# GLA low-rank gate path: the gate-logit matmul rebuilt on stacked high/low float32r operands

A Trainium2 kernel in raw Bass, reviewed for correctness before it was run.

## The reference

~~~python
import jax, jax.numpy as jnp
from jax import lax
import numpy as np
D_MODEL = 1024
BATCH = 1
SEQ = 512
DEPTH = 2
N_META = 16
EXPAND = 2
D_INNER = EXPAND * D_MODEL
N_A = DEPTH // 2
N_B = DEPTH - N_A
GLA_HEADS = 4
GLA_DK_TOTAL = D_INNER // 2
GLA_HEAD_K = GLA_DK_TOTAL // GLA_HEADS
GLA_HEAD_V = D_INNER // GLA_HEADS
GLA_GATE_RANK = 16
GLA_GATE_NORMALIZER = 16.0
GLA_CHUNK = 16
GLA_IN_COLS = 2 * GLA_DK_TOTAL + D_INNER + GLA_GATE_RANK + D_INNER
FOX_HEADS = 16
FOX_HEAD_DIM = D_INNER // FOX_HEADS
FOX_BLOCK = 128
FOX_IN_COLS = 2 * D_INNER
KV_COLS = 2 * D_INNER + FOX_HEADS
RMS_EPS = 1e-6
NEG_INF = -1e30
kernel_name = "gla_fox_yoco_meta_hybrid"
def rmsnorm(x, g):
    xf = x.astype(jnp.float32)
    y = xf * lax.rsqrt(jnp.mean(xf * xf, axis=-1, keepdims=True) + RMS_EPS)
    return (y * g.astype(jnp.float32)).astype(x.dtype)
def gla_chunked(q, k, v, log_a):
    B, L, H, dk = q.shape
    dv = v.shape[-1]
    n_chunks = L // GLA_CHUNK
    def to_chunks(t):
        return t.reshape(B, n_chunks, GLA_CHUNK, H, t.shape[-1]).transpose(1, 0, 3, 2, 4)
    qc, kc, vc, gc = to_chunks(q), to_chunks(k), to_chunks(v), to_chunks(log_a.astype(jnp.float32))
    causal = jnp.tril(jnp.ones((GLA_CHUNK, GLA_CHUNK), dtype=bool))
    def step(S, inp):
        qn, kn, vn, gn = inp
        b = jnp.cumsum(gn, axis=-2)
        b_last = b[..., -1:, :]
        q_dec = qn * jnp.exp(b)
        k_inv = kn * jnp.exp(-b)
        k_rem = kn * jnp.exp(b_last - b)
        attn = jnp.where(causal, jnp.einsum('bhik,bhjk->bhij', q_dec, k_inv), 0.0)
        o = jnp.einsum('bhij,bhjv->bhiv', attn, vn) + jnp.einsum('bhik,bhkv->bhiv', q_dec, S)
        S = jnp.exp(b_last[..., 0, :])[..., None] * S + jnp.einsum('bhjk,bhjv->bhkv', k_rem, vn)
        return S, o
    S0 = jnp.zeros((B, H, dk, dv), jnp.float32)
    _, o = lax.scan(step, S0, (qc, kc, vc, gc))
    return o.transpose(1, 0, 3, 2, 4).reshape(B, L, H, dv).astype(v.dtype)
def gla_layer(h, norm_g, w_in, w_gate_up, b_gate, head_norm_g, w_out):
    B, L, _ = h.shape
    proj = rmsnorm(h, norm_g) @ w_in
    o1 = GLA_DK_TOTAL
    o2 = 2 * GLA_DK_TOTAL
    o3 = o2 + D_INNER
    o4 = o3 + GLA_GATE_RANK
    q, k, v, g_low, r = jnp.split(proj, [o1, o2, o3, o4], axis=-1)
    log_a = jax.nn.log_sigmoid((g_low @ w_gate_up + b_gate).astype(jnp.float32)) / GLA_GATE_NORMALIZER
    q = q.reshape(B, L, GLA_HEADS, GLA_HEAD_K) * (GLA_HEAD_K ** -0.5)
    k = k.reshape(B, L, GLA_HEADS, GLA_HEAD_K)
    v = v.reshape(B, L, GLA_HEADS, GLA_HEAD_V)
    log_a = log_a.reshape(B, L, GLA_HEADS, GLA_HEAD_K)
    o = gla_chunked(q, k, v, log_a)
    o = rmsnorm(o, head_norm_g).reshape(B, L, D_INNER)
    return h + (o * jax.nn.silu(r)) @ w_out
def fox_shared_kv(h, kv_norm_g, w_kv, b_forget):
    B, L, _ = h.shape
    proj = rmsnorm(h, kv_norm_g) @ w_kv
    k, v, f_logit = jnp.split(proj, [D_INNER, 2 * D_INNER], axis=-1)
    k = k.reshape(B, L, FOX_HEADS, FOX_HEAD_DIM).transpose(0, 2, 1, 3)
    v = v.reshape(B, L, FOX_HEADS, FOX_HEAD_DIM).transpose(0, 2, 1, 3)
    log_f = jax.nn.log_sigmoid((f_logit + b_forget).astype(jnp.float32))
    cum = jnp.cumsum(log_f, axis=1).transpose(0, 2, 1)
    return k, v, cum
def fox_layer(h, norm_g, w_in, w_out, k, v, cum):
    B, L, _ = h.shape
    q, r = jnp.split(rmsnorm(h, norm_g) @ w_in, 2, axis=-1)
    q = q.reshape(B, L, FOX_HEADS, FOX_HEAD_DIM).transpose(0, 2, 1, 3) * (FOX_HEAD_DIM ** -0.5)
    bounds = [0, N_META] + list(range(N_META + FOX_BLOCK, L + 1, FOX_BLOCK))
    outs = []
    for start, end in zip(bounds[:-1], bounds[1:]):
        s = jnp.einsum('bhqd,bhkd->bhqk', q[:, :, start:end], k[:, :, :end]).astype(jnp.float32)
        s = s + cum[:, :, start:end, None] - cum[:, :, None, :end]
        causal = jnp.arange(start, end)[:, None] >= jnp.arange(end)[None, :]
        p = jax.nn.softmax(jnp.where(causal, s, NEG_INF), axis=-1)
        outs.append(jnp.einsum('bhqk,bhkd->bhqd', p.astype(v.dtype), v[:, :, :end]))
    o = jnp.concatenate(outs, axis=2).transpose(0, 2, 1, 3).reshape(B, L, D_INNER)
    return h + (o * jax.nn.silu(r)) @ w_out
def setup_inputs(seed: int = 0) -> dict:
    key = jax.random.key(seed)
    ks = jax.random.split(key, 16)
    f32 = jnp.float32
    nrm = lambda k, shape, scale: jax.random.normal(k, shape, f32) * scale
    return {
        "x": nrm(ks[0], (BATCH, SEQ, D_MODEL), 1.0),
        "meta_tokens": nrm(ks[1], (N_META, D_MODEL), 1.0),
        "norm_g": 1.0 + nrm(ks[2], (DEPTH, D_MODEL), 0.02),
        "gla_w_in": nrm(ks[3], (N_A, D_MODEL, GLA_IN_COLS), D_MODEL ** -0.5),
        "gla_w_gate_up": nrm(ks[4], (N_A, GLA_GATE_RANK, GLA_DK_TOTAL), GLA_GATE_RANK ** -0.5),
        "gla_b_gate": nrm(ks[5], (N_A, GLA_DK_TOTAL), 0.02),
        "gla_head_norm_g": 1.0 + nrm(ks[6], (N_A, GLA_HEAD_V), 0.02),
        "gla_w_out": nrm(ks[7], (N_A, D_INNER, D_MODEL), 0.5 * D_INNER ** -0.5),
        "kv_norm_g": 1.0 + nrm(ks[8], (D_MODEL,), 0.02),
        "fox_w_kv": nrm(ks[9], (D_MODEL, KV_COLS), D_MODEL ** -0.5),
        "fox_b_forget": nrm(ks[10], (FOX_HEADS,), 0.02),
        "fox_w_in": nrm(ks[11], (N_B, D_MODEL, FOX_IN_COLS), D_MODEL ** -0.5),
        "fox_w_out": nrm(ks[12], (N_B, D_INNER, D_MODEL), 0.5 * D_INNER ** -0.5),
        "final_norm_g": 1.0 + nrm(ks[13], (D_MODEL,), 0.02),
    }
def reference(x, meta_tokens, norm_g, gla_w_in, gla_w_gate_up, gla_b_gate, gla_head_norm_g,
              gla_w_out, kv_norm_g, fox_w_kv, fox_b_forget, fox_w_in, fox_w_out, final_norm_g):
    B = x.shape[0]
    meta = jnp.broadcast_to(meta_tokens[None].astype(x.dtype), (B, N_META, D_MODEL))
    h = jnp.concatenate([meta, x], axis=1)
    k_sh = v_sh = cum_sh = None
    for layer in range(DEPTH):
        if layer < N_A:
            h = gla_layer(h, norm_g[layer], gla_w_in[layer], gla_w_gate_up[layer], gla_b_gate[layer],
                          gla_head_norm_g[layer], gla_w_out[layer])
        else:
            if layer == N_A:
                k_sh, v_sh, cum_sh = fox_shared_kv(h, kv_norm_g, fox_w_kv, fox_b_forget)
            j = layer - N_A
            h = fox_layer(h, norm_g[layer], fox_w_in[j], fox_w_out[j], k_sh, v_sh, cum_sh)
    h = rmsnorm(h, final_norm_g)
    return h[:, N_META:]
_drawn_inputs = setup_inputs
def setup_inputs(seed=0):
    import zlib
    import numpy as np
    out = dict(_drawn_inputs(seed))
    spreads = {}
    factors = {'norm_g': 4.274,
     'gla_b_gate': 8.0,
     'gla_head_norm_g': 8.0,
     'kv_norm_g': 8.0,
     'fox_b_forget': 8.0,
     'final_norm_g': 2.746}
    for name, (base, spread) in spreads.items():
        noise = np.random.default_rng([zlib.crc32(name.encode()), seed]).standard_normal(out[name].shape)
        drawn = base * np.exp(spread * noise) if base else spread * noise
        out[name] = __import__('jax').numpy.asarray(drawn.astype(out[name].dtype))
    for name, factor in factors.items():
        out[name] = (out[name] * factor).astype(out[name].dtype)
    return out
~~~

## The kernel before

This version passed the check below.

Parts that the change does not touch are left out, as marked.

~~~python
import concourse.bass as bass
from concourse import mybir
from contextlib import ExitStack
F32 = mybir.dt.float32
F32R = mybir.dt.float32r
I32 = mybir.dt.int32
ALU = mybir.AluOpType
ACT = mybir.ActivationFunctionType
AX = mybir.AxisListType
P = 128
D_MODEL = 1024
D_INNER = 2 * D_MODEL
META = 16
SEQ = 512
T = META + SEQ
HALF = T // 2
KT = D_MODEL // P
BLK = 128
NBLK = SEQ // BLK
BANK = 512
CH = 1024
GLA_HEADS = 4
GLA_DK, GLA_DV = D_INNER // 2 // GLA_HEADS, D_INNER // GLA_HEADS
CT, VT = GLA_DK // P, GLA_DV // P
GLA_Q_SCALE = GLA_DK ** -0.5
GATE_NORM = 16.0
RANK = 16
FOX_HEADS = 16
FOX_Q_SCALE = (D_INNER // FOX_HEADS) ** -0.5
YT = D_INNER // P
EPS = 1e-6
LO_RING, HI_RING = 6, 4
AHEAD = 3
C_IDENT, C_BELOW, C_NEG, C_RESET = 0, 128, 256, 384
C_HEAD = C_RESET + T
C_ONES = C_HEAD + FOX_HEADS
C_ALL = C_ONES + P
G_NORM0, G_KV, G_NORM1, G_FIN, B_GATE, G_HEAD, B_F, V_ALL = 0, 8, 16, 24, 32, 40, 44, 45
OFF_W = [T - BLK * (j + 1) for j in range(NBLK)]
QJ_AT = [0, 400, 672, 816]
QJ_ALL = 832
SC_DIAG = [(6, 272), (5, 0), (6, 0), (7, 0)]
SC_OFF = [(4, 0), (5, 128), (6, 128), (7, 128)]
SC_LAST = (7, 144)
A_DIAG = [1072, 400, 800, 1200]
A_OFF = [0, 528, 928, 1328]
A_LAST = 1344
A_ALL = 1360
KEYS = [META + BLK * (b + 1) for b in range(NBLK)]
SUB_AT = [sum(KEYS[:b]) for b in range(NBLK)]
SUB_ALL = sum(KEYS)
PR_W = [BLK * (b + 2) for b in range(NBLK - 1)] + [T]
PT_AT = [(4, 0), (5, 0), (6, 0), (6, 288), (5, 416)]
PT_Q0 = [0, 96, 224, 352, 480]
AF_AT = [0, 512, 928, 1216, 1376]
AF_ALL = 1408
EXPS = ["qd", "kd", "q32", "k32", "q64", "k64", "kb", "qb", "eb", "qm", "km"]
DIFS = ["32", "64", "128", "end"]
MULS = ["qd", "q32", "q64", "qj3", "qj2", "qj1", "qj0", "qc2", "qc1", "qc0", "qm", "kd", "k32", "k64", "kb", "km"]
ROOTS = ["x", "h0", "h1", "h2", "h3", "x2", "first", "second"]
HS = SEQ // 2
WARM = 12
R_HI, R_MID, R_LO, R_ALL = 0, 32, 64, 64 + META
ROOT_AT, CUM_AT = 272, 432
# ... lines 65 to 74 left out
JOBS = (["LOW"] + [j for h in range(GLA_HEADS) for j in gla_jobs(h)] + [f"W{d}" for d in range(KT)]
        + ["k0", "LOWF", "q0", "v0", "x0", "v1"] + [j for h in range(FOX_HEADS) for j in fox_step(h)] + [f"w{d}" for d in range(KT)])
JOB = {j: n for n, j in enumerate(JOBS)}
PLACE, BEFORE = {}, {}
# ... lines 79 to 91 left out
CHUNKS = ([c for h in range(GLA_HEADS) for c in gla_strips(h)] + [f"W{d}{half}" for d in range(KT) for half in "ab"]
          + ["k0", "q0", "v0", "v1"] + [j for h in range(FOX_HEADS) for j in fox_step(h) if j[0] in "rkqv"]
          + [f"w{d}{half}" for d in range(KT) for half in "ab"])
CHUNK = {c: n for n, c in enumerate(CHUNKS)}
assert [j for j in JOBS if j in CHUNK] == [c for c in CHUNKS if c[0] not in "Ww"]
def span(j):
    return BLK * j, min(BLK, T - BLK * j)
def two(ap):
    return ap.rearrange("p (h n) -> p h n", h=2)
def program(nc, xT, consts, vecs, w_low, w_up, w_all, w_f, out):
    with ExitStack() as c:
        def sb(name, shape, dt=F32, on=c):
            return on.enter_context(nc.sbuf_tensor(name, shape, dt))
        def sem(name):
            return c.enter_context(nc.semaphore(name))
        psum = c.enter_context(nc.psum_tensor("psum", [P, 8 * BANK], F32))
# ... lines 108 to 120 left out
        rtok = sb("rtok", [P, NBLK + 1])
        f_raw = sb("f_raw", [P, KT, RANK])
        f_w = sb("f_w", [P, KT, 48], F32R)
        zeros = sb("zeros", [P, P])
        with ExitStack() as one:
# ... lines 126 to 150 left out
            with ExitStack() as two_:
                low_raw = sb("low_raw", [P, KT, RANK], F32, two_)
                low_w = sb("low_w", [P, KT, 48], F32R, two_)
        with ExitStack() as one:
# ... lines 155 to 169 left out
                    sub = sb("sub", [P, SUB_ALL], F32, three)
                    cum_t = sb("cum_t", [P, NBLK, FOX_HEADS], F32, three)
                    a_hi = sb("a_hi", [P, AF_ALL], F32R, three)
                    a_lo = sb("a_lo", [P, AF_ALL], F32R, three)
                    pr1 = sb("pr1", [P, PR_W[1]], F32, three)
                    top = sb("top", [P, NBLK], F32, three)
                    tot = sb("tot", [P, NBLK], F32, three)
                    inv = sb("inv", [P, NBLK], F32, three)
                    sb("f_rest", [P, 2 * KT * T - 2 * SEQ - 2 * T - 2 * (NBLK + 1) * P - SUB_ALL - NBLK * FOX_HEADS - 2 * AF_ALL - PR_W[1] - 3 * NBLK], F32, three)
                    x2h = sb("x2h", [P, KT, SEQ], F32R, three)
                    x2l = sb("x2l", [P, KT, SEQ], F32R, three)
                    pr = [sb(f"pr{b}", [P, PR_W[b]], F32, three) if b != 1 else pr1 for b in range(NBLK)]
        glow = y[0:48, 12, :]
        up = y[0:48, 13:15, :].rearrange("p a n -> p (a n)")[:, 0:D_INNER // 2]
        fb, f_a, f_t = y[0:FOX_HEADS, 15, :], y[0:FOX_HEADS, 14, :], y[0:FOX_HEADS, 13, :]
        fkf = acc
        gvt2 = (gvt[:], y[:, YT - 1, :])
        fsr, fvt = sq[:, 0, 0:SEQ], sq[:, 1, :]
        z_lo = y_lo[:, :, 0:SEQ]
        ident = cst[:, C_IDENT:C_IDENT + P]
        below = cst[:, C_BELOW:C_BELOW + P].bitcast(I32)
        above = cst[:, C_NEG:C_NEG + P]
        reset = cst[:, C_RESET:C_RESET + T]
        ones = cst[:, C_ONES:C_ONES + P]
        def bank(b, c0=0, c1=BANK, p0=0, p1=P):
            return psum[p0:p1, b * BANK + c0:b * BANK + c1]
        def halves(b, rows=P):
            return psum[0:rows, b * BANK:(b + 2) * BANK].rearrange("p (h n) -> p h n", h=2)[:, :, 0:HALF]
        def slot(job):
            return PLACE[job]
        def joined(b):
            return psum[:, (b + 1) * BANK - BLK:(b + 1) * BANK + T - BLK]
        sums = nc.dram_tensor("sums", (FOX_HEADS, T), F32, kind="Internal").ap()
        x_loaded = [sem(f"x_loaded{k}") for k in range(KT)]
        w_loaded = [sem(f"w_loaded{n}") for n in range(LO_RING)]
        ones_loaded = sem("ones_loaded")
        first_loaded, first_hi, first_lo = (sem(n) for n in ("first_loaded", "first_hi", "first_lo"))
        vec_loaded, low_loaded, cst_loaded, up_loaded, f_loaded, stored = (
            sem(n) for n in ("vec_loaded", "low_loaded", "cst_loaded", "up_loaded", "f_loaded", "stored"))
        hi_made, lo_made = sem("hi_made"), sem("lo_made")
        job_done, half_done, sums_done, score_done, rtok_done, prob_done = (
            sem(n) for n in ("job_done", "half_done", "sums_done", "score_done", "rtok_done", "prob_done"))
        xh_made, xl_made, squared, added, rooted, rstd_made, rtok_made = (
            sem(n) for n in ("xh_made", "xl_made", "squared", "added", "rooted", "rstd_made", "rtok_made"))
        low_hi, low_lo, f_hi_made, f_lo_made, zeroed, stack_zeroed, up_zeroed, glow_copied, glow_made = (
            sem(n) for n in ("low_hi", "low_lo", "f_hi_made", "f_lo_made", "zeroed", "stack_zeroed", "up_zeroed", "glow_copied", "glow_made"))
        q_made, k_made, vt_made, r_made, silu_made, vhi_made, vlo_made = (
            sem(n) for n in ("q_made", "k_made", "vt_made", "r_made", "silu_made", "vhi_made", "vlo_made"))
        g_abs, g_exp, g_ln, g_min, g_log, g_cum, dif_made, exp_made, mul_made = (
            sem(n) for n in ("g_abs", "g_exp", "g_ln", "g_min", "g_log", "g_cum", "dif_made", "exp_made", "mul_made"))
        masked, ghi_made, glo_made, hsq_made, hacc_made, y_made, yn_made, yhi_made, ylo_made = (
            sem(n) for n in ("masked", "ghi_made", "glo_made", "hsq_made", "hacc_made", "y_made", "yn_made", "yhi_made", "ylo_made"))
        h_made, zh_made, zl_made, x2h_made, x2l_made = (sem(n) for n in ("h_made", "zh_made", "zl_made", "x2h_made", "x2l_made"))
        fsq_made, facc_made = sem("fsq_made"), sem("facc_made")
        f_copied, f_sum, f_logit, f_abs, f_exp, f_ln, f_min, f_log, f_cum, cum_done, cum_made, sums_kept, sub_loaded, sub_made, pads = (
            sem(n) for n in ("f_copied", "f_sum", "f_logit", "f_abs", "f_exp", "f_ln", "f_min", "f_log", "f_cum", "cum_done",
                             "cum_made", "sums_kept", "sub_loaded", "sub_made", "pads"))
        kf_made, khi_made, klo_made, qf_made, qhi_made, qlo_made, biased = (
            sem(n) for n in ("kf_made", "khi_made", "klo_made", "qf_made", "qhi_made", "qlo_made", "biased"))
        fvt_made, fvhi_made, fvlo_made, fr_made, fsilu_made = (
            sem(n) for n in ("fvt_made", "fvhi_made", "fvlo_made", "fr_made", "fsilu_made"))
        max_made, prob_made, inv_made, prob_scaled, ahi_made, alo_made, fy_made, zhi_made, zlo_made = (
            sem(n) for n in ("max_made", "prob_made", "inv_made", "prob_scaled", "ahi_made", "alo_made", "fy_made", "zhi_made", "zlo_made"))
        o_made, osq_made, oacc_made, scaled, final_made, tail_done = (
            sem(n) for n in ("o_made", "osq_made", "oacc_made", "scaled", "final_made", "tail_done"))
        def wait_slot(pe, job):
            b = BEFORE[job]
            if b is None:
                return
            kind = b[0]
            if b == "LOW":
                pe.wait_ge(glow_copied, 1)
            elif b == "LOWF":
                pe.wait_ge(f_sum, 1)
            elif kind in "GQKVRXA":
                h, n = int(b[1]), int(b[2])
                if kind == "G":
                    pe.wait_ge(g_abs, 2 * h + n + 1)
                    pe.wait_ge(g_min, 2 * h + n + 1)
                elif kind == "Q":
                    pe.wait_ge(q_made, 2 * h + n + 1)
                elif kind == "K":
                    pe.wait_ge(k_made, 2 * h + n + 1)
                elif kind == "V":
# ... lines 254 to 290 left out
        def _(sp):
            def load(n):
                if n >= LO_RING:
                    wait_chunk_used(sp, n - LO_RING)
                sp.dma_start(raw[:, n % LO_RING, :], w_all[n]).then_inc(w_loaded[n % LO_RING], 16)
            sp.dma_start(vec[:], vecs).then_inc(vec_loaded, 16)
            sp.dma_start(low_raw[:], w_low).then_inc(low_loaded, 16)
            for k in range(KT):
                sp.dma_start(hT[:, k, :], xT[:, k, :]).then_inc(x_loaded[k], 16)
                if k == 0:
                    sp.dma_start(raw[:, 0, 0:CH // 2], w_all[0, :, 0:CH // 2]).then_inc(first_loaded, 16)
                if k == 2:
                    sp.dma_start(raw[:, 0, CH // 2:CH], w_all[0, :, CH // 2:CH]).then_inc(w_loaded[0], 16)
            load(1)
            sp.dma_start(ones, consts[:, C_ONES:C_ALL]).then_inc(ones_loaded, 16)
            load(2)
            sp.dma_start(cst[:, 0:C_ONES], consts[:, 0:C_ONES]).then_inc(cst_loaded, 16)
            load(3)
            sp.wait_ge(up_zeroed, 1)
            sp.dma_start(up[0:RANK, :], w_up).then_inc(up_loaded, 16)
            sp.dma_start(up[32:32 + RANK, :], w_up).then_inc(up_loaded, 16)
            sp.dma_start(f_raw[:], w_f).then_inc(f_loaded, 16)
            def spread_sums(h):
                if h:
                    sp.wait_ge(biased, NBLK * h)
                else:
                    sp.wait_ge(f_cum, 1)
                    sp.dma_start(sums, fb).then_inc(sums_kept, 16)
                    sp.wait_ge(sums_kept, 16)
                for b in range(NBLK):
                    n = KEYS[b]
                    sp.dma_start(sub[:, SUB_AT[b]:SUB_AT[b] + n], sums[h:h + 1, 0:n].to_broadcast([P, n])).then_inc(sub_loaded, 16)
            spread = {CHUNK["v1"] + LO_RING: 0}
            spread.update({CHUNK[f"r{h - 1}"] + LO_RING: h for h in range(1, FOX_HEADS)})
# ... lines 325 to 328 left out
            for half in range(2):
                c0 = half * HS
                for d in range(0, KT, 2):
                    sp.wait_ge(final_made, half * KT + d + 2)
                    sp.dma_start(out[:, d:d + 2, c0:c0 + HS], hT[:, d:d + 2, META + c0:META + c0 + HS]).then_inc(stored, 16)
            sp.wait_ge(stored, 16 * KT)
        @block.gpsimd
        def _(pool):
            pool.wait_ge(cst_loaded, 16)
            for h in range(FOX_HEADS):
                pool.wait_ge(sub_loaded, 16 * NBLK * (h + 1))
                for b in range(NBLK):
                    diag = sub[:, SUB_AT[b] + KEYS[b] - BLK:SUB_AT[b] + KEYS[b]]
                    nc.gpsimd.tensor_tensor(diag, diag, above, ALU.add).then_inc(sub_made, 1)
        @block.scalar
        def _(act):
# ... lines 345 to 353 left out
            def root(name, n_values, half=None):
                n = ROOTS.index(name)
                act.wait_ge(sums_done, n + 1)
                if n:
                    act.wait_ge(rstd_made, n)
                dst = two(sq[:, 0, :]) if half is None else sq[:, 0, half * HS:half * HS + HS]
                src = halves(4) if half is None else bank(4 + half, 0, HS)
                nc.scalar.activation(dst, src, ACT.Sqrt, scale=1.0 / n_values, bias=eps[:]).then_inc(rooted, 1)
            act.wait_ge(vec_loaded, 16)
            act.wait_ge(low_loaded, 16)
            act.wait_ge(zeroed, 2)
            nc.scalar.activation(rtok[:, 0:1], eps[:], ACT.Sqrt)
            act.wait_ge(zeroed, 3)
            nc.scalar.activation(low_w[:, :, 0:RANK], low_raw[:], ACT.Copy).then_inc(low_hi, 1)
            for k in range(KT):
                act.wait_ge(x_loaded[k], 16)
                nc.scalar.activation(xh[:, k, :], hT[:, k, :], ACT.Copy, scale=vec[:, G_NORM0 + k:G_NORM0 + k + 1]).then_inc(xh_made, 1)
                if k == 0:
                    act.wait_ge(first_loaded, 16)
                    nc.scalar.activation(w_hi[:, 0, 0:CH // 2], raw[:, 0, 0:CH // 2], ACT.Copy).then_inc(first_hi, 1)
                if k == 2:
                    act.wait_ge(w_loaded[0], 16)
                    nc.scalar.activation(w_hi[:, 0, CH // 2:CH], raw[:, 0, CH // 2:CH], ACT.Copy).then_inc(hi_made, 1)
            split(1)
            for k in range(KT):
                if k >= 2:
                    act.wait_ge(added, max(1, k - 2))
                nc.scalar.activation(sq[:, k % 2, :], hT[:, k, :], ACT.Square).then_inc(squared, 1)
            done(act, "LOW")
            nc.scalar.activation(two(glow), halves(slot("LOW"), 48), ACT.Copy).then_inc(glow_copied, 1)
            split(2)
            act.wait_ge(zeroed, 2)
            root("x", D_MODEL)
            def gate_abs(h, t):
                done(act, f"G{h}{t}")
                if h:
                    act.wait_ge(mul_made, (h - 1) * len(MULS) + MULS.index("qj0") + 1)
                col = B_GATE + h * CT + t
                nc.scalar.activation(two(s1[:, t, :]), halves(slot(f"G{h}{t}")), ACT.Abs, bias=vec[:, col:col + 1]).then_inc(g_abs, 1)
            def gate_log(h):
                act.wait_ge(g_abs, 2 * h + 2)
                nc.scalar.activation(s1[:], s1[:], ACT.Exp, scale=-1.0).then_inc(g_exp, 1)
                act.wait_ge(g_exp, h + 1)
                nc.scalar.activation(s1[:], s1[:], ACT.Ln, bias=1.0).then_inc(g_ln, 1)
            def dif(h, name):
                act.wait_ge(dif_made, h * len(DIFS) + DIFS.index(name) + 1)
            def gla_value(h, v):
                done(act, f"V{h}{v}")
                if 4 * h + v >= 2:
                    done(act, f"X{h}{v - 2}" if v >= 2 else f"X{h - 1}{v + 2}")
                nc.scalar.activation(two(gvt2[v % 2]), halves(slot(f"V{h}{v}")), ACT.Copy).then_inc(vt_made, 1)
            def decays(h):
                if h:
# ... lines 407 to 431 left out
            def gla_values_hi(h, v):
# ... lines 433 to 438 left out
                if n == 0:
                    act.wait_ge(stack_zeroed, 1)
                for r in (R_HI, R_MID):
                    nc.scalar.activation(gv_hi[r:r + META, NBLK, :], bank(x, 0, P, 0, META), ACT.Copy, scale=rtok[0:META, NBLK:NBLK + 1])
                for b in range(NBLK):
# ... lines 444 to 458 left out
            def gla_scores_hi(h):
# ... lines 460 to 469 left out
                if h == 0:
                    act.wait_ge(stack_zeroed, 2)
                nc.scalar.activation(g_hi[R_LO:R_ALL, A_LAST:A_ALL], bank(7, 144, 160, 0, META), ACT.Copy)
                nc.scalar.activation(g_hi[R_HI:META, A_LAST:A_ALL], bank(7, 144, 160, 0, META), ACT.Copy).then_inc(ghi_made, 1)
            def y_high(h):
                act.wait_ge(yn_made, 2 * h + 2)
# ... lines 476 to 478 left out
            for h in range(GLA_HEADS):
# ... lines 480 to 487 left out
                else:
# ... lines 489 to 494 left out
                    if h == 1:
                        act.wait_ge(f_loaded, 16)
                        act.wait_ge(zeroed, 4)
                        nc.scalar.activation(f_w[:, :, 0:RANK], f_raw[:], ACT.Copy).then_inc(f_hi_made, 1)
                    ahead(f"K{h}0")
                decays(h)
# ... lines 501 to 551 left out
            H = FOX_HEADS
# ... lines 553 to 562 left out
            def fox_value(h):
# ... lines 564 to 566 left out
                else:
                    act.wait_ge(facc_made, KT - 1)
                nc.scalar.activation(two(fvt), halves(slot(f"v{h}")), ACT.Copy).then_inc(fvt_made, 1)
            def fox_values_hi(h):
                x = slot(f"x{h}")
# ... lines 572 to 575 left out
                if h == 0:
                    act.wait_ge(stack_zeroed, 3)
                for r in (R_HI, R_MID):
                    nc.scalar.activation(fv_hi[r:r + META, NBLK, :], bank(x, 0, P, 0, META), ACT.Copy, scale=rtok[0:META, NBLK:NBLK + 1])
# ... lines 580 to 592 left out
            def probs_hi(h):
# ... lines 594 to 598 left out
                if h == 0:
                    act.wait_ge(stack_zeroed, 4)
                nc.scalar.activation(a_hi[R_LO:R_ALL, 1376:1408], bank(5, 416, 448, 0, META), ACT.Copy)
                nc.scalar.activation(a_hi[R_HI:META, 1376:1408], bank(5, 416, 448, 0, META), ACT.Copy).then_inc(ahi_made, 1)
                nc.scalar.activation(a_hi[:, 928:1376], bank(6, 0, 448), ACT.Copy).then_inc(ahi_made, 1)
            def z_high(n0, n1):
# ... lines 605 to 681 left out
        def _(dve):
            def split(n):
# ... lines 684 to 686 left out
                nc.vector.tensor_tensor(w_lo[:, n % LO_RING, :], raw[:, n % LO_RING, :], w_hi[:, n % HI_RING, :].bitcast(F32),
                                        ALU.subtract).then_inc(lo_made, 1)
            def ahead(name):
                split(CHUNK[name] + AHEAD)
            def tt(out, a, b, op, made):
                nc.vector.tensor_tensor(out, a, b, op).then_inc(made, 1)
            def inverse(name, dst):
                n = ROOTS.index(name)
                dve.wait_ge(rooted, n + 1)
                nc.vector.reciprocal(dst, sq[:, 0, :]).then_inc(rstd_made, 1)
            nc.vector.memset(zeros[:], 0.0).then_inc(zeroed, 1)
            nc.vector.memset(eps[:], EPS).then_inc(zeroed, 1)
            nc.vector.memset(low_w[:].rearrange("p k n -> p (k n)").bitcast(F32), 0.0).then_inc(zeroed, 1)
            nc.vector.memset(f_w[:].rearrange("p k n -> p (k n)").bitcast(F32), 0.0).then_inc(zeroed, 1)
            nc.vector.memset(up, 0.0).then_inc(up_zeroed, 1)
            dve.wait_ge(low_hi, 1)
            tt(low_w[:, :, 32:48], low_raw[:], low_w[:, :, 0:RANK].bitcast(F32), ALU.subtract, low_lo)
            dve.wait_ge(vec_loaded, 16)
            for k in range(KT):
                dve.wait_ge(xh_made, k + 1)
                nc.vector.scalar_tensor_tensor(xl[:, k, :], hT[:, k, :], vec[:, G_NORM0 + k:G_NORM0 + k + 1], xh[:, k, :].bitcast(F32),
                                               op0=ALU.mult, op1=ALU.subtract).then_inc(xl_made, 1)
                if k == 0:
                    dve.wait_ge(first_hi, 1)
                    tt(w_lo[:, 0, 0:CH // 2], raw[:, 0, 0:CH // 2], w_hi[:, 0, 0:CH // 2].bitcast(F32), ALU.subtract, first_lo)
                if k == 2:
                    dve.wait_ge(hi_made, 1)
                    tt(w_lo[:, 0, CH // 2:CH], raw[:, 0, CH // 2:CH], w_hi[:, 0, CH // 2:CH].bitcast(F32), ALU.subtract, lo_made)
            split(1)
            for k in range(1, KT):
                dve.wait_ge(squared, k + 1)
                if k == 1:
                    tt(acc[:], sq[:, 0, :], sq[:, 1, :], ALU.add, added)
                else:
                    dve.wait_ge(added, k - 1)
                    tt(acc[:], acc[:], sq[:, k % 2, :], ALU.add, added)
            split(2)
            nc.vector.memset(gv_hi[0:R_ALL, NBLK, :].bitcast(F32), 0.0).then_inc(stack_zeroed, 1)
            dve.wait_ge(glow_copied, 1)
            nc.vector.memset(g_hi[0:R_ALL, A_LAST:A_ALL].bitcast(F32), 0.0).then_inc(stack_zeroed, 1)
            inverse("x", rstd[:])
            dve.wait_ge(rstd_made, 1)
            dve.wait_ge(glow_copied, 1)
            tt(glow, glow, rstd[0:48, :], ALU.mult, glow_made)
            def gate_min(h, t):
                dve.wait_ge(g_abs, 2 * h + t + 1)
                if h:
                    dve.wait_ge(exp_made, h * len(EXPS))
                col = B_GATE + h * CT + t
                nc.vector.tensor_scalar(two(s2[:, t, :]), halves(slot(f"G{h}{t}")), vec[:, col:col + 1], 0.0, ALU.add, ALU.min).then_inc(g_min, 1)
            def gate_sums(h):
                dve.wait_ge(g_ln, h + 1)
                dve.wait_ge(g_min, 2 * h + 2)
                tt(s2[:], s2[:], s1[:], ALU.subtract, g_log)
                dve.wait_ge(g_log, h + 1)
                for t in range(CT):
                    nc.vector.tensor_tensor_scan(b_[:, t, :], reset, s2[:, t, :], 0.0, ALU.mult, ALU.add).then_inc(g_cum, 1)
            def minus_at(out, width, mid):
                v = b_[:, :, 0:SEQ].rearrange("p t (a n) -> p t a n", n=width)
                ref = v[:, :, :, mid:mid + 1].to_broadcast([P, CT, SEQ // width, width])
                tt(out[:, :, 0:SEQ].rearrange("p t (a n) -> p t a n", n=width), v, ref, ALU.subtract, dif_made)
            def exped(h, name):
                dve.wait_ge(exp_made, h * len(EXPS) + EXPS.index(name) + 1)
# ... lines 750 to 924 left out
            y_low(3)
            dve.wait_ge(f_hi_made, 1)
            tt(f_w[:, :, 32:48], f_raw[:], f_w[:, :, 0:RANK].bitcast(F32), ALU.subtract, f_lo_made)
            for d in range(KT):
# ... lines 929 to 941 left out
                nc.vector.scalar_tensor_tensor(zl[:, d, :], hT[:, d, :], vec[:, G_KV + d:G_KV + d + 1], zh[:, d, :].bitcast(F32),
                                               op0=ALU.mult, op1=ALU.subtract).then_inc(zl_made, 1)
                if d:
                    ahead(f"W{d}b")
                dve.wait_ge(x2h_made, d + 1)
                nc.vector.scalar_tensor_tensor(x2l[:, d, :], hT[:, d, META:T], vec[:, G_NORM1 + d:G_NORM1 + d + 1], x2h[:, d, :].bitcast(F32),
                                               op0=ALU.mult, op1=ALU.subtract).then_inc(x2l_made, 1)
            H = FOX_HEADS
            nc.vector.memset(fv_hi[0:R_ALL, NBLK, :].bitcast(F32), 0.0).then_inc(stack_zeroed, 1)
            nc.vector.memset(a_hi[0:R_ALL, AF_AT[NBLK]:AF_ALL].bitcast(F32), 0.0).then_inc(stack_zeroed, 1)
            inverse("x2", rstd[:])
            def fox_key(h):
# ... lines 954 to 983 left out
            def subtract_sums(h, b):
# ... lines 985 to 990 left out
                if b == NBLK - 1:
                    o, off = two(o), two(off)
                nc.vector.scalar_tensor_tensor(o, off, cum_t[:, b, h:h + 1], scores(b), op0=ALU.subtract, op1=ALU.subtract).then_inc(biased, 1)
            def maximum(h, b):
                dve.wait_ge(biased, NBLK * h + b + 1)
# ... lines 996 to 1047 left out
            dve.wait_ge(f_abs, 1)
            nc.vector.tensor_scalar(fb, fb, vec[0:H, B_F:B_F + 1], 0.0, ALU.add, ALU.min).then_inc(f_min, 1)
            keys_lo(0)
            for b in range(NBLK - 1):
# ... lines 1052 to 1055 left out
            dve.wait_ge(f_log, 1)
            nc.vector.tensor_tensor_scan(fb, ones[0:H, 0:1].to_broadcast([H, T]), f_t, 0.0, ALU.mult, ALU.add).then_inc(f_cum, 1)
            ahead("q0")
            fox_query(0)
# ... lines 1060 to 1126 left out
            def last_inverse(half):
                n = ROOTS.index("first") + half
                dve.wait_ge(rooted, n + 1)
                cols = slice(half * HS, half * HS + HS)
                nc.vector.reciprocal(rstd[:, cols], sq[:, 0, cols]).then_inc(rstd_made, 1)
                dve.wait_ge(rstd_made, n + 1)
                dve.wait_ge(scaled, KT + half)
# ... lines 1134 to 1146 left out
            last_scale(1, 0, KT)
        @block.tensor
        def _(pe):
            def weights(name):
# ... lines 1151 to 1153 left out
            def project(parts, w, x, ktiles, first, last, before=None):
                for k in ktiles:
                    if before is not None:
                        before(k)
                    for a, b in ((0, 0), (0, 1), (1, 0)):
                        for o, c0, c1 in parts:
                            i = nc.tensor.matmul(o, w[a][:, k % KT, :], x[b][:, k, c0:c1], start=k == first and a == b == 0,
                                                 stop=k == last and a == 1)
                return i
            def whole(job):
                o = halves(slot(job))
                return [(o[:, 0, :], 0, HALF), (o[:, 1, :], HALF, T)]
            def strip(job, x, before=None):
                w = weights(job)
# ... lines 1168 to 1173 left out
            def low_rank(job, w, x, k):
                o = halves(slot(job), 48)
                for part in range(2):
                    for h in range(2):
                        i = nc.tensor.matmul(o[:, h, :], w[:, k, :], x[part][:, k, h * HALF:(h + 1) * HALF],
                                             start=k == part == 0, stop=k == KT - 1 and part == 1)
                return i
            def sum_squares(name):
                for h in range(2):
                    i = nc.tensor.matmul(halves(4)[:, h, :], ones, acc[:, h * HALF:(h + 1) * HALF], start=True, stop=True)
                i.then_inc(sums_done, 1)
            def rstd_by_token():
                for b in range(NBLK + 1):
                    t0, w = span(b)
                    i = nc.tensor.transpose(bank(4, ROOT_AT + 32 * b, ROOT_AT + 32 * b + 32, 0, w), rstd[0:32, t0:t0 + w], ident[0:32, 0:32])
                i.then_inc(rtok_done, 1)
            def transposed(job, src):
                x = slot(job)
                wait_slot(pe, job)
                nc.tensor.transpose(bank(x, 0, P, 0, META), src[:, SEQ:T], ident)
                for b in range(NBLK):
                    i = nc.tensor.transpose(bank(x + 1, b * P, (b + 1) * P), src[:, b * P:(b + 1) * P], ident)
                i.then_inc(job_done, 1)
            PARTS = ((0, 0), (0, 1), (1, 0))
            x1 = (xh[:], xl[:])
            def gate_logits(h, t):
                job = f"G{h}{t}"
                wait_slot(pe, job)
                c0 = h * GLA_DK + t * P
                for n in range(2):
                    i = nc.tensor.matmul(halves(slot(job))[:, n, :], up[:, c0:c0 + P], glow[:, n * HALF:(n + 1) * HALF], start=True, stop=True)
                i.then_inc(job_done, 1)
            def gla_scores(h):
                pe.wait_ge(mul_made, (h + 1) * len(MULS))
                pe.wait_ge(rooted, h + 1)
                pe.wait_ge(vlo_made, 4 * h + 1)
                def mm(out, lhs, rhs):
                    for t in range(CT):
                        i = nc.tensor.matmul(out, lhs[:, t], rhs[:, t], start=t == 0, stop=t == CT - 1)
                    return i
                for j in range(NBLK):
                    bk, c0 = SC_OFF[j]
                    mm(bank(bk, c0, c0 + OFF_W[j]), kb[:, :, j * BLK:(j + 1) * BLK], qj[:, :, QJ_AT[j]:QJ_AT[j] + OFF_W[j]])
                def tile(j, u, kind, t):
# ... lines 1218 to 1223 left out
                    else:
                        x = slice(j * BLK + p0, j * BLK + p0 + 32)
                        out, lhs, rhs = (c0 + p0, c0 + p0 + 32), kd[:, t, x], qd[:, t, x]
                    nc.tensor.matmul(bank(bk, out[0], out[1], p0, p0 + 32), lhs, rhs, start=t == 0, stop=t == CT - 1)
                for j in range(NBLK):
                    for t in range(CT):
# ... lines 1230 to 1240 left out
            def gla_attend(h, v):
# ... lines 1242 to 1247 left out
                for a, b in PARTS:
                    nc.tensor.matmul(bank(x, BANK - BLK, BANK), vs[a][:, 0, :], gs[b][:, A_DIAG[0]:A_DIAG[0] + BLK], start=a == b == 0, stop=a == 1)
                for a, b in PARTS:
                    nc.tensor.matmul(bank(x + 1, 0, 400), vs[a][:, 0, :], gs[b][:, A_OFF[0]:A_OFF[0] + 400], start=a == b == 0, stop=False)
                for j in range(1, NBLK):
                    w = BLK + OFF_W[j]
                    for a, b in PARTS:
                        nc.tensor.matmul(bank(x + 1, 400 - w, 400), vs[a][:, j, :], gs[b][:, A_DIAG[j]:A_DIAG[j] + w], start=False, stop=False)
                nc.tensor.matmul(bank(x + 1, 384, 400), gv_hi[0:R_ALL, NBLK, :], g_hi[0:R_ALL, A_LAST:A_ALL], start=False, stop=True).then_inc(job_done, 1)
            pe.wait_ge(zeroed, 1)
            for n in range(WARM):
                nc.tensor.matmul(bank(2, 0, P), zeros[:], zeros[:], start=True, stop=True)
            pe.wait_ge(low_lo, 1)
            w = [m[:, 0, :].rearrange("p (k n) -> p k n", n=P) for m in (w_hi, w_lo)]
            for k in range(KT):
                pe.wait_ge(xl_made, k + 1)
                i = low_rank("LOW", low_w[:], x1, k)
                if k == KT - 1:
                    i.then_inc(job_done, 1)
                if k == 0:
                    pe.wait_ge(first_lo, 1)
                if k == KT // 2:
                    pe.wait_ge(lo_made, 1)
                i = project(whole("Q00"), w, x1, range(k, k + 1), 0, KT - 1)
            i.then_inc(job_done, 1)
            def sum_input(k):
                if k == KT - 1:
                    pe.wait_ge(ones_loaded, 16)
                    pe.wait_ge(added, KT - 1)
                    sum_squares("x")
            strip("Q01", x1, sum_input)
            def first_gate(k):
                if k == 5:
                    pe.wait_ge(glow_made, 1)
                    pe.wait_ge(up_loaded, 32)
                    gate_logits(0, 0)
            def second_gate(k):
                if k == 2:
                    gate_logits(0, 1)
            def gla_transposed(h, v):
                pe.wait_ge(vt_made, 4 * h + v + 1)
                transposed(f"X{h}{v}", gvt2[v % 2])
            for h in range(GLA_HEADS):
                if h:
                    strip(f"Q{h}0", x1)
                    gate_logits(h, 1)
                    pe.wait_ge(hacc_made, 3 * h)
# ... lines 1295 to 1323 left out
                if h + 1 < GLA_HEADS:
                    gate_logits(h + 1, 0)
            ys = (y_hi[:], y_lo[:])
            def y_ready(k):
                pe.wait_ge(ylo_made, k + 1)
# ... lines 1329 to 1352 left out
            project(whole("k0"), w, xk, range(KT - 2, KT), 0, KT - 1, lambda k: pe.wait_ge(zl_made, k + 1)).then_inc(job_done, 1)
            pe.wait_ge(f_lo_made, 1)
            wait_slot(pe, "LOWF")
            for k in range(KT):
# ... lines 1357 to 1375 left out
            S_AT = [(7, 272), (7, 0), (6, 0), (4, 0)]
# ... lines 1377 to 1410 left out
            def fox_attend(h):
# ... lines 1412 to 1421 left out
                nc.tensor.matmul(bank(slot(job), PT_Q0[NBLK], SEQ), fv_hi[0:R_ALL, NBLK, :], a_hi[0:R_ALL, AF_AT[NBLK]:AF_ALL],
                                 start=False, stop=True).then_inc(job_done, 1)
            H = FOX_HEADS
            zs = (z_hi[:], z_lo)
# ... lines 1426 to 1460 left out
            def last_sum(half):
                pe.wait_ge(oacc_made, KT - 1 + half)
                nc.tensor.matmul(bank(4 + half, 0, HS), ones, acc[:, half * HS:half * HS + HS], start=True, stop=True).then_inc(sums_done, 1)
            wait_slot(pe, f"w{KT - 1}")
            last_part(0, "a", range(0, 8))
# ... lines 1466 to 1470 left out
def kernel(x, meta_tokens, norm_g, gla_w_in, gla_w_gate_up, gla_b_gate, gla_head_norm_g, gla_w_out, kv_norm_g,
# ... lines 1472 to 1528 left out
    aps = [nc.dram_tensor(k, v.shape, F32, kind="ExternalInput").ap() for k, v in ins.items()]
    out = nc.dram_tensor("outT", (P, KT, SEQ), F32, kind="ExternalOutput").ap()
# ... lines 1531 to 1534 left out
~~~

## The change

The gate logits came from a float32 matmul over 48 rows, in which the high-weight and low-weight halves of the low-rank product were both multiplied by the same up-projection. The change adds those two halves first, scales the sum by `rstd`, and splits both it and the up-projection into rounded float32r high parts and remainders. The parts are stacked at rows 0, 32 and 64 of one 80-row operand. One float32r matmul per half then gives hi·hi + hi·lo + lo·hi, as the kernel's `project` does.

~~~diff
--- before.py
+++ after.py
@@ -178,10 +178,12 @@
                     sb("f_rest", [P, 2 * KT * T - 2 * SEQ - 2 * T - 2 * (NBLK + 1) * P - SUB_ALL - NBLK * FOX_HEADS - 2 * AF_ALL - PR_W[1] - 3 * NBLK], F32, three)
                     x2h = sb("x2h", [P, KT, SEQ], F32R, three)
                     x2l = sb("x2l", [P, KT, SEQ], F32R, three)
                     pr = [sb(f"pr{b}", [P, PR_W[b]], F32, three) if b != 1 else pr1 for b in range(NBLK)]
-        glow = y[0:48, 12, :]
-        up = y[0:48, 13:15, :].rearrange("p a n -> p (a n)")[:, 0:D_INNER // 2]
+        glow, glow_b = y[0:RANK, 11, :], y[0:RANK, 8, :]
+        up = y[0:RANK, 9:11, :].rearrange("p a n -> p (a n)")[:, 0:D_INNER // 2]
+        g_stack = y_lo[0:R_ALL, 12, :]
+        up_stack = y_lo[0:R_ALL, 13:15, :].rearrange("p a n -> p (a n)")[:, 0:D_INNER // 2]
         fb, f_a, f_t = y[0:FOX_HEADS, 15, :], y[0:FOX_HEADS, 14, :], y[0:FOX_HEADS, 13, :]
         fkf = acc
         gvt2 = (gvt[:], y[:, YT - 1, :])
         fsr, fvt = sq[:, 0, 0:SEQ], sq[:, 1, :]
@@ -210,10 +212,10 @@
         job_done, half_done, sums_done, score_done, rtok_done, prob_done = (
             sem(n) for n in ("job_done", "half_done", "sums_done", "score_done", "rtok_done", "prob_done"))
         xh_made, xl_made, squared, added, rooted, rstd_made, rtok_made = (
             sem(n) for n in ("xh_made", "xl_made", "squared", "added", "rooted", "rstd_made", "rtok_made"))
-        low_hi, low_lo, f_hi_made, f_lo_made, zeroed, stack_zeroed, up_zeroed, glow_copied, glow_made = (
-            sem(n) for n in ("low_hi", "low_lo", "f_hi_made", "f_lo_made", "zeroed", "stack_zeroed", "up_zeroed", "glow_copied", "glow_made"))
+        low_hi, low_lo, f_hi_made, f_lo_made, zeroed, stack_zeroed, g_stack_zeroed, glow_copied, glow_summed, glow_made, glow_hi, glow_lo, up_hi, up_lo = (
+            sem(n) for n in ("low_hi", "low_lo", "f_hi_made", "f_lo_made", "zeroed", "stack_zeroed", "g_stack_zeroed", "glow_copied", "glow_summed", "glow_made", "glow_hi", "glow_lo", "up_hi", "up_lo"))
         q_made, k_made, vt_made, r_made, silu_made, vhi_made, vlo_made = (
             sem(n) for n in ("q_made", "k_made", "vt_made", "r_made", "silu_made", "vhi_made", "vlo_made"))
         g_abs, g_exp, g_ln, g_min, g_log, g_cum, dif_made, exp_made, mul_made = (
             sem(n) for n in ("g_abs", "g_exp", "g_ln", "g_min", "g_log", "g_cum", "dif_made", "exp_made", "mul_made"))
@@ -237,9 +239,9 @@
             if b is None:
                 return
             kind = b[0]
             if b == "LOW":
-                pe.wait_ge(glow_copied, 1)
+                pe.wait_ge(glow_summed, 1)
             elif b == "LOWF":
                 pe.wait_ge(f_sum, 1)
             elif kind in "GQKVRXA":
                 h, n = int(b[1]), int(b[2])
@@ -305,11 +307,9 @@
             sp.dma_start(ones, consts[:, C_ONES:C_ALL]).then_inc(ones_loaded, 16)
             load(2)
             sp.dma_start(cst[:, 0:C_ONES], consts[:, 0:C_ONES]).then_inc(cst_loaded, 16)
             load(3)
-            sp.wait_ge(up_zeroed, 1)
-            sp.dma_start(up[0:RANK, :], w_up).then_inc(up_loaded, 16)
-            sp.dma_start(up[32:32 + RANK, :], w_up).then_inc(up_loaded, 16)
+            sp.dma_start(up, w_up).then_inc(up_loaded, 16)
             sp.dma_start(f_raw[:], w_f).then_inc(f_loaded, 16)
             def spread_sums(h):
                 if h:
                     sp.wait_ge(biased, NBLK * h)
@@ -379,12 +379,20 @@
                 if k >= 2:
                     act.wait_ge(added, max(1, k - 2))
                 nc.scalar.activation(sq[:, k % 2, :], hT[:, k, :], ACT.Square).then_inc(squared, 1)
             done(act, "LOW")
-            nc.scalar.activation(two(glow), halves(slot("LOW"), 48), ACT.Copy).then_inc(glow_copied, 1)
+            nc.scalar.activation(two(glow_b), psum[32:32 + RANK, slot("LOW") * BANK:(slot("LOW") + 2) * BANK].rearrange("p (h n) -> p h n", h=2)[:, :, 0:HALF],
+                                 ACT.Copy).then_inc(glow_copied, 1)
             split(2)
             act.wait_ge(zeroed, 2)
+            act.wait_ge(up_loaded, 16)
+            act.wait_ge(g_stack_zeroed, 1)
+            for r in (R_HI, R_MID):
+                nc.scalar.activation(up_stack[r:r + RANK, :], up, ACT.Copy).then_inc(up_hi, 1)
             root("x", D_MODEL)
+            act.wait_ge(glow_made, 1)
+            for r in (R_HI, R_LO):
+                nc.scalar.activation(g_stack[r:r + RANK, :], glow, ACT.Copy).then_inc(glow_hi, 1)
             def gate_abs(h, t):
                 done(act, f"G{h}{t}")
                 if h:
                     act.wait_ge(mul_made, (h - 1) * len(MULS) + MULS.index("qj0") + 1)
@@ -697,9 +705,9 @@
             nc.vector.memset(zeros[:], 0.0).then_inc(zeroed, 1)
             nc.vector.memset(eps[:], EPS).then_inc(zeroed, 1)
             nc.vector.memset(low_w[:].rearrange("p k n -> p (k n)").bitcast(F32), 0.0).then_inc(zeroed, 1)
             nc.vector.memset(f_w[:].rearrange("p k n -> p (k n)").bitcast(F32), 0.0).then_inc(zeroed, 1)
-            nc.vector.memset(up, 0.0).then_inc(up_zeroed, 1)
+            nc.vector.memset(y[0:R_ALL, 12:15, :], 0.0).then_inc(g_stack_zeroed, 1)
             dve.wait_ge(low_hi, 1)
             tt(low_w[:, :, 32:48], low_raw[:], low_w[:, :, 0:RANK].bitcast(F32), ALU.subtract, low_lo)
             dve.wait_ge(vec_loaded, 16)
             for k in range(KT):
@@ -723,12 +731,18 @@
             split(2)
             nc.vector.memset(gv_hi[0:R_ALL, NBLK, :].bitcast(F32), 0.0).then_inc(stack_zeroed, 1)
             dve.wait_ge(glow_copied, 1)
             nc.vector.memset(g_hi[0:R_ALL, A_LAST:A_ALL].bitcast(F32), 0.0).then_inc(stack_zeroed, 1)
+            tt(two(glow), halves(slot("LOW"), RANK), two(glow_b), ALU.add, glow_summed)
+            dve.wait_ge(up_hi, 1)
+            tt(up_stack[R_LO:R_LO + RANK, :], up, up_stack[R_HI:R_HI + RANK, :].bitcast(F32), ALU.subtract, up_lo)
             inverse("x", rstd[:])
             dve.wait_ge(rstd_made, 1)
-            dve.wait_ge(glow_copied, 1)
-            tt(glow, glow, rstd[0:48, :], ALU.mult, glow_made)
+            dve.wait_ge(glow_summed, 1)
+            tt(glow, glow, rstd[0:RANK, :], ALU.mult, glow_made)
+            dve.wait_ge(glow_made, 1)
+            dve.wait_ge(glow_hi, 1)
+            tt(g_stack[R_MID:R_MID + RANK, :], glow, g_stack[R_HI:R_HI + RANK, :].bitcast(F32), ALU.subtract, glow_lo)
             def gate_min(h, t):
                 dve.wait_ge(g_abs, 2 * h + t + 1)
                 if h:
                     dve.wait_ge(exp_made, h * len(EXPS))
@@ -1200,9 +1214,9 @@
                 job = f"G{h}{t}"
                 wait_slot(pe, job)
                 c0 = h * GLA_DK + t * P
                 for n in range(2):
-                    i = nc.tensor.matmul(halves(slot(job))[:, n, :], up[:, c0:c0 + P], glow[:, n * HALF:(n + 1) * HALF], start=True, stop=True)
+                    i = nc.tensor.matmul(halves(slot(job))[:, n, :], up_stack[:, c0:c0 + P], g_stack[:, n * HALF:(n + 1) * HALF], start=True, stop=True)
                 i.then_inc(job_done, 1)
             def gla_scores(h):
                 pe.wait_ge(mul_made, (h + 1) * len(MULS))
                 pe.wait_ge(rooted, h + 1)
@@ -1276,11 +1290,13 @@
                     pe.wait_ge(added, KT - 1)
                     sum_squares("x")
             strip("Q01", x1, sum_input)
             def first_gate(k):
-                if k == 5:
-                    pe.wait_ge(glow_made, 1)
-                    pe.wait_ge(up_loaded, 32)
+                if k == 7:
+                    pe.wait_ge(glow_hi, 2)
+                    pe.wait_ge(glow_lo, 1)
+                    pe.wait_ge(up_hi, 2)
+                    pe.wait_ge(up_lo, 1)
                     gate_logits(0, 0)
             def second_gate(k):
                 if k == 2:
                     gate_logits(0, 1)
~~~

## The check

The check is the build for the chip, then a run in the instruction-level simulator with its race detector on. The run must end, and the outputs must be finite and agree with the reference within bounds. The ways it can end:

A. it passes
B. a data race: two accesses to the same memory (SBUF, PSUM or DRAM) that nothing orders, a PSUM bank conflict among them
C. a semaphore race: a wait that different increments can meet, or an increment or clear that is not ordered with a wait and can change what the wait sees
D. deadlock or hang: instructions wait on each other for ever, whether the build finds the cycle, the simulator stops, or the run times out
E. NaN or inf turns up in an output or on the way
F. wrong values: finite, but they differ from the reference by more than the check allows
G. a read of memory that was never written or still holds another tile's data, or an access out of bounds
H. the build refuses the kernel: no space, an operand or instruction that the hardware rules do not allow, or a check of the builder such as low-precision accumulation
I. the chip stops the program with an error

## The review, before the run

**Storage, the riskiest point.** The stacks are views of `y_lo` (`g_stack = y_lo[0:R_ALL, 12, :]`, `up_stack` in 13:15). The zero fill goes through `y`: `nc.vector.memset(y[0:R_ALL, 12:15, :], 0.0)`. Rows 16–31 and 48–63 have no other writer, so this holds only if `y_lo` occupies the bytes of `y`.

The declarations are left out, but the evidence points that way:
- Raw scratch moved from slots 12–14 to 8–11, which is needed only if the two overlap.
- `y` and `y_lo` each take 16·528 words, and a separate `y_lo` would strain SBUF.
- `w_lo` and `raw` share a ring index in the same in-place style.

If they did not alias, the matmul would read unwritten rows. This place deserves the least trust.

**Slot lifetimes.** Going by four value tiles per head, slots 8–11 are overwritten at head 2 and slots 12–14 at head 3. Raw `up`, `glow` and `glow_b` are finished before G00. The stacks are last read by `gate_logits(3, 1)`, ahead of head 3's attention. `gvt2` uses slot 15, which the memset does not reach.

**Stack contents.** `up_stack` holds hi, hi, lo at rows 0, 32, 64, and `g_stack` holds hi, lo, hi. The product is hi·hi + hi·lo + lo·hi, and only lo·lo is dropped. `gv_hi`/`g_hi` already run an 80-row float32r matmul whose pads were zeroed as F32.

**LOW bank in PSUM.** ACT reads partitions 32–47 after `done(act, "LOW")`. DVE reads partitions 0–15 after `dve.wait_ge(glow_copied, 1)`, so the reads do not overlap. The next job in the slot now waits `glow_summed`, the later reader. `sum_squares` writes banks 4 and 5 without a slot wait; the old ACT copy of LOW was not ordered against it either, so LOW cannot sit there.

**Counts.**
- `up_loaded`: one DMA gives 16, and ACT waits 16. The only visible wait for 32 is removed.
- `up_hi`: two increments. DVE waits 1, and the first is the row-0 copy it reads. PE waits 2.
- `glow_hi`: two increments, with the same pattern.
- `glow_summed`, `glow_made`, `glow_lo`, `up_lo`, `g_stack_zeroed`: one each, waited at 1.
- `stack_zeroed` and `zeroed` keep their numbering.
- About 127 semaphores in all, against the 256 on the core, of which some are reserved.

**Ordering.** ACT waits `up_loaded` and `g_stack_zeroed` before the first copy. DVE's `up_lo` inherits both through `up_hi`. The DVE remainder writes follow the memset through the ACT waits. The `glow` read-after-write cases wait `glow_summed` and then `glow_made`. ACT's second high copy writes rows 64–79 while DVE writes rows 32–47, which are disjoint. PE waits for all four stack semaphores.

**Deadlock.**
- ACT: glow_b, `split(2)`, up copies, root, wait `glow_made`, glow copies.
- DVE: `split(2)`, sum, wait `up_hi`, `up_lo`, inverse, `glow_made`, wait `glow_hi`, `glow_lo`.
- `root` needs `sums_done`, which PE issues inside Q01 before it reaches the gate.
- If Q01 takes LOW's slot, `glow_summed` still comes before DVE's wait on `up_hi`.

No cycle appears. Moving the gate from k = 5 to k = 7 keeps G00's increment before that strip's own, so `job_done` order stands. `sum_input` already relies on k = 7 being visited.

**Shapes and rules.** `up` uses 1024 of 1056 words. `two(glow)`, the PSUM view and `two(glow_b)` are all [16, 2, 264]. Each DVE subtract or add starts its SBUF inputs at partition 0; only outputs move to 32 or 64. ACT copies that change start partition already exist. The sum takes one PSUM input, and each matmul half stays in its own bank.

**Numerics.** Summing before the split is algebraically the old result. The three-term float32r form is what `project` uses and what passed.

**Left open.** Hidden lines could still name `up_zeroed` or use y slots 8–11 early. Nothing visible suggests either.

A 88%, B 3%, C 1%, D 2%, E 0.5%, F 2%, G 2%, H 1%, I 0.5%.

Forecast: A.

## The result

The version read memory that it had not written, or went out of bounds.

~~~text
RuntimeError: Attempt to read data for sbuf tensor y_lo (id: 12) accessed memory that's potentially conflicting with
  - y (line 104, 
~~~

## The repair

A later version passed the same check. Against the failing version:

~~~diff
--- before.py
+++ after.py
@@ -700,19 +700,19 @@
                 nc.vector.tensor_tensor(out, a, b, op).then_inc(made, 1)
             def inverse(name, dst):
                 n = ROOTS.index(name)
                 dve.wait_ge(rooted, n + 1)
                 nc.vector.reciprocal(dst, sq[:, 0, :]).then_inc(rstd_made, 1)
             nc.vector.memset(zeros[:], 0.0).then_inc(zeroed, 1)
             nc.vector.memset(eps[:], EPS).then_inc(zeroed, 1)
             nc.vector.memset(low_w[:].rearrange("p k n -> p (k n)").bitcast(F32), 0.0).then_inc(zeroed, 1)
             nc.vector.memset(f_w[:].rearrange("p k n -> p (k n)").bitcast(F32), 0.0).then_inc(zeroed, 1)
-            nc.vector.memset(y[0:R_ALL, 12:15, :], 0.0).then_inc(g_stack_zeroed, 1)
+            nc.vector.memset(y_lo[0:R_ALL, 12:15, :].bitcast(F32), 0.0).then_inc(g_stack_zeroed, 1)
             dve.wait_ge(low_hi, 1)
             tt(low_w[:, :, 32:48], low_raw[:], low_w[:, :, 0:RANK].bitcast(F32), ALU.subtract, low_lo)
             dve.wait_ge(vec_loaded, 16)
             for k in range(KT):
                 dve.wait_ge(xh_made, k + 1)
                 nc.vector.scalar_tensor_tensor(xl[:, k, :], hT[:, k, :], vec[:, G_NORM0 + k:G_NORM0 + k + 1], xh[:, k, :].bitcast(F32),
                                                op0=ALU.mult, op1=ALU.subtract).then_inc(xl_made, 1)
                 if k == 0:
                     dve.wait_ge(first_hi, 1)
~~~

## Why

**The fault.** Two names are used for one piece of SBUF, and the zero fill goes through a different name from the read. The stacks are views of `y_lo`:

- `g_stack = y_lo[0:R_ALL, 12, :]`
- `up_stack = y_lo[0:R_ALL, 13:15, :]...`

The pad rows are cleared by `nc.vector.memset(y[0:R_ALL, 12:15, :], 0.0)`, which names `y`. The message says that a read of `y_lo` touched memory "potentially conflicting with" `y`. So the two tensors overlap, and the simulator kept those bytes as belonging to `y`.

**The arithmetic.** `R_ALL` is 64 + 16 = 80 rows. Through `y_lo` the code writes three blocks of 16 rows in each stack:

- rows 0–15 and 32–47 of `up_stack`, by ACT's loop over `(R_HI, R_MID)`
- rows 64–79 of `up_stack`, by DVE's `up_lo` subtract
- rows 0–15 and 64–79 of `g_stack`, by ACT
- rows 32–47 of `g_stack`, by DVE

That makes 48 rows. Rows 16–31 and 48–63, 32 rows in all, get nothing through `y_lo`; their only visible writer is the memset through `y`.

**Order of events.** DVE clears the slots early, under the name `y`. ACT and DVE then fill their 16-row blocks under the name `y_lo`. The two subtracts read back only rows 0–15, which ACT had written through `y_lo`. The first visible read that spans the pads is `gate_logits(0, 0)`, called in `first_gate` at `k == 7`. Its matmul takes `up_stack[:, c0:c0 + P]` and `g_stack[:, n * HALF:(n + 1) * HALF]`, each over all 80 rows. The cut message names no instruction, so this choice rests on the code. "line 104" counts out to the `return` of the helper `sb`, where these SBUF tensors are made, so it does not locate the read.

**The repair.** One line changes: `nc.vector.memset(y_lo[0:R_ALL, 12:15, :].bitcast(F32), 0.0).then_inc(g_stack_zeroed, 1)`. All 80 rows of slots 12–14 are now written through the tensor that is later read. The `.bitcast(F32)` follows the other pad fills, as in `gv_hi[0:R_ALL, NBLK, :].bitcast(F32)`. Engine, place in the queue, semaphore and extent stay the same.

Whether this cures wrong data or only satisfies the checker depends on where `y_lo` starts relative to `y`. If both start at the same byte, both memsets put zeros in the same words, and only the owner of the bytes changes. If they overlap at an offset, the old memset missed some of the words that are read, and the repair may correct real values. The declarations are left out, so this stays open. The move of the raw scratch to slots 8–11 of `y` suggests equal starts but does not prove it.

**What has no part in it.** Everything else in the change is identical in the passing version: the new semaphores, the moved gate at `k == 7`, the sum of the LOW halves, the splits and the order of the stacked terms. That run also uses slots 8–11 as `y` and slots 12–14 as `y_lo` side by side. Overlap of the tensors as wholes is therefore no offence; the bytes read decide.

## On a chip

If `y` and `y_lo` start at the same byte, a chip would find the zeros and only the checker objects. If they are offset, some words of the pad rows would hold whatever lay there and the gate logits could be wrong. This rests on the code, and the declarations that would decide it are left out.

## The review in hindsight

The review picked out the right line as deserving the least trust, and listed the right pad rows, but took a necessary condition for a sufficient one. Its sentences "so this holds only if `y_lo` occupies the bytes of `y`" and "If they did not alias, the matmul would read unwritten rows." are right as far as they go. The step that went wrong came next: it gathered evidence for overlap and took overlap as closing the point. It assumed without checking that a write through one tensor counts as a write for another on the same bytes. Here the simulator refused a read of bytes that still belonged to another tensor, so overlap was the failing case, and no overlap would have failed too, as unwritten rows. For two separate tensors neither branch led to a pass.

The printed code offered a cue. The pad fills of `low_w`, `gv_hi`, `g_hi`, `fv_hi` and `a_hi` each name the tensor that the matmul reads, with `.bitcast(F32)`. Among these printed pad fills, the changed memset is the one that names another tensor. The review cited `gv_hi`/`g_hi` as precedent for zeroed pads without comparing the names.

Its checks of counts, ordering, deadlock and numerics concern semaphores, order and arithmetic that the repair left alone and that then passed.

## What to carry to other kernels

When one region of SBUF has two tensor names, list for every read each row and column it covers, and find that the last write to it before the read goes through the same name. Pad rows of stacked matmul operands need this most, since their only writer is often a memset placed far away. Finding that two tensors share bytes does not make a fill through one count, in this simulator, for a read through the other; here such a read was refused.
